# A change to a kernel

A Trainium2 kernel in Tile. Each change is traced through the code before it is run; then its result is given, and at the end why.

## The inputs

From the reference program:

~~~python
D_MODEL = 1024
BATCH = 1
SEQ = 1024
DEPTH = 2
GRID_W = 64
CTX_LEN = 256
HY_CH = 512
HY_ORDER = 2
HY_EMB = 33
HY_BANDS = (HY_EMB - 1) // 2
HY_FFN = 64
HY_SHORT = 3
HY_DECAY_MIN = math.log(100.0) / 1.5
HY_DECAY_MAX = math.log(100.0) / 0.3
NA_HEADS = 8
NA_HD = 64
NA_WIN_R = 8
NA_WIN_C = 16
NA_QCB = 16
NA_KCB = 32
MLA_HEADS = 8
MLA_Q_RANK = 384
MLA_KV_RANK = 256
MLA_NOPE = 64
MLA_ROPE = 32
MLA_V = 96
ROPE_THETA = 10000.0
Q_BLOCK = 128
FN_CH = 256
FN_GROUPS = 4
FN_GD = FN_CH // FN_GROUPS
D_FF = 4 * D_MODEL
N_EVEN = (DEPTH + 1) // 2
N_ODD = DEPTH // 2
ALPHA = (2.0 * DEPTH) ** 0.25
OUT_SCALE = (8.0 * DEPTH) ** -0.25
LN_EPS = 1e-5
kernel_name = 'hybrid_hyena_natten_mla_fnet_dit'
~~~

The reference program's inputs, by name, type and shape:

~~~text
x: float32 [1, 1024, 1024]
c: float32 [1, 1024]
ctx: float32 [1, 256, 1024]
c_ctx: float32 [1024]
mod_w: float32 [2, 1024, 6144]
mod_b: float32 [2, 6144]
ln_g: float32 [2, 2, 1024]
ln_b: float32 [2, 2, 1024]
mlp_w1: float32 [2, 1024, 4096]
mlp_w2: float32 [2, 4096, 1024]
ab_w_in: float32 [1, 1024, 3072]
ab_w_out: float32 [1, 1024, 1024]
hy_conv_w: float32 [1, 3, 1536]
hy_w1: float32 [1, 33, 64]
hy_b1: float32 [1, 64]
hy_freq: float32 [1, 64]
hy_w2: float32 [1, 64, 64]
hy_b2: float32 [1, 64]
hy_w3: float32 [1, 64, 2048]
hy_log_decay: float32 [1, 2048]
hy_skip: float32 [1, 2, 512]
na_rpb: float32 [1, 8, 15, 31]
cd_w_in: float32 [1, 1024, 928]
cd_w_out: float32 [1, 1024, 1024]
mla_q_norm: float32 [1, 384]
mla_w_uq: float32 [1, 384, 768]
mla_kv_norm: float32 [1, 256]
mla_w_ukv: float32 [1, 256, 1280]
fn_norm_g: float32 [1, 256]
fn_norm_b: float32 [1, 256]
~~~

## The kernel

This version passes the check below. Parts that the changes do not touch are left out, as marked.

~~~python
import math
from contextlib import ExitStack
import numpy as np
import concourse.bass as bass
import concourse.tile as tile
from concourse import mybir
from concourse.masks import make_identity
F32 = mybir.dt.float32
F32R = mybir.dt.float32r
AF = mybir.ActivationFunctionType
ALU = mybir.AluOpType
AX = mybir.AxisListType
PSUM = bass.MemoryType.PSUM
DRAM = bass.MemoryType.DRAM
D = 1024
L = 1024
LC = 256
T = L + LC
NTT = T // 128
KT = D // 128
FF = 4096
HY = 512
NH = 8
# ... lines 24 to 94 left out
    for nm, n, r in (("l", L, 4), ("c", LC, 2)):
# ... lines 96 to 110 left out
def split(k, src, hi, lo, eng=None):
# ... lines 112 to 114 left out
def mm3(k, out, lh, ll, rh, rl, start, stop):
    t = k.nc.tensor
    t.matmul(out, lh, rh, start=start, stop=False)
    t.matmul(out, lh, rl, start=False, stop=False)
    t.matmul(out, ll, rh, start=False, stop=stop)
# ... lines 120 to 143 left out
    for kt in range(KT):
        ps = ps_pool.tile([128, 512], F32, tag=ps_tag, name="tr_ps")
# ... lines 146 to 153 left out
def setup(k, es):
    nc, tc = k.nc, k.tc
    c = es.enter_context(tc.tile_pool(name="const", bufs=1))
    dr = es.enter_context(tc.tile_pool(name="scratch", bufs=1, space=DRAM))
    k.cpool = c
    k.ident = c.tile([128, 128], F32, name="ident")
# ... lines 160 to 167 left out
    k.yab = dr.tile([D, T], F32, name="yab")
    k.ycd = dr.tile([D, L], F32, name="ycd")
# ... lines 170 to 175 left out
def vectors(k):
    nc, tc = k.nc, k.tc
    with tc.tile_pool(name="vecp", bufs=1) as vp, tc.tile_pool(name="vecps", bufs=1, space=PSUM) as pp:
# ... lines 179 to 199 left out
        nc.vector.reciprocal(out=e, in_=e)
        nc.vector.tensor_tensor(out=k.silu.rearrange("p k c -> p c k"), in0=cv.rearrange("p (c k) -> p c k", c=2), in1=e.rearrange("p (c k) -> p c k", c=2), op=ALU.mult)
def mod_chunk(k, l, j, wp, pp, tag):
    nc = k.nc
    ps = pp.tile([128, 512], F32, tag=tag, name="mod_ps")
    for q in range(4):
        w = wp.tile([128, KT, 256], F32, tag="modw", name="modw")
        c0 = j * 1024 + q * 256
# ... lines 208 to 213 left out
    bias = k.modb[l][:, j * 8:(j + 1) * 8].unsqueeze(2).to_broadcast([128, 8, 2])
# ... lines 215 to 229 left out
        ps = pp.tile([128, 512], F32, tag=tag, name="gate_ps")
# ... lines 231 to 239 left out
def load_tables(k, pool, names):
    nc = k.nc
    out = {}
    for nm in names:
        pair = []
        for part in "hl":
            src = k.consts[nm + part]
# ... lines 247 to 251 left out
        out[nm] = pair
    return out
def sine(k, pool, ps, n, fr, fb, out):
# ... lines 255 to 262 left out
    nc.vector.tensor_scalar(out=a, in0=ps, scalar1=fr, scalar2=fb, op0=ALU.mult, op1=ALU.add)
    nc.vector.tensor_scalar(out=q, in0=a, scalar1=1.0 / (2 * math.pi), scalar2=magic, op0=ALU.mult, op1=ALU.add)
    nc.vector.tensor_scalar(out=q, in0=q, scalar1=magic, scalar2=None, op0=ALU.subtract)
    for cc in (c1, c2, c3):
        nc.vector.scalar_tensor_tensor(out=a, in0=q, scalar=-cc, in1=a, op0=ALU.mult, op1=ALU.add)
    nc.vector.tensor_scalar(out=a, in0=a, scalar1=3.1415925, scalar2=-3.1415925, op0=ALU.min, op1=ALU.max)
    nc.scalar.activation(out=out, in_=a, func=AF.Sin)
# ... lines 270 to 276 stand in the diff
        tab = load_tables(k, cp, ("fwl", "fwc"))
        w1 = cp.tile([33, 64], F32, name="f_w1")
        w2 = cp.tile([64, 64], F32, name="f_w2")
        nc.sync.dma_start(out=w1, in_=k.hy_w1[0])
        nc.sync.dma_start(out=w2, in_=k.hy_w2[0])
        zf = cp.tile([33, T], F32, name="f_zf")
        nc.sync.dma_start(out=zf[:, :L], in_=k.consts["zfl"])
        nc.sync.dma_start(out=zf[:, L:], in_=k.consts["zfc"])
        col = cp.tile([64, 3], F32, name="f_col")
        for i, a in enumerate((k.hy_freq, k.hy_b1, k.hy_b2)):
            nc.sync.dma_start(out=col[:, i:i + 1], in_=a.rearrange("o n -> n o"))
        fb = cp.tile([64, 2], F32, name="f_fb")
        nc.vector.tensor_scalar(out=fb, in0=col[:, 1:3], scalar1=col[:, 0:1], scalar2=None, op0=ALU.mult)
        hid = cp.tile([64, T], F32, name="f_hid")
        hid2 = cp.tile([128, T], F32R, name="f_hid2")
        tmp = cp.tile([64, T], F32, name="f_hid2f")
# ... lines 293 to 305 left out
        for o in range(2):
            for c in range(2):
                w3 = wk.tile([128, 2, 256], F32, tag="f_w3", name="f_w3")
                src = k.hy_w3[0].rearrange("k (o f c m) -> k o f c m", o=2, f=2, c=2)[:, o, :, c, :]
# ... lines 310 to 338 left out
                def dft(nm, kt, r, n_p, base, re_of, ps):
                    th, tl = tab[nm]
# ... lines 341 to 345 left out
                def pair(nm, kt, r0, r1, n_p, base, re_of):
# ... lines 347 to 350 left out
                    sb = wk.tile([128, 512], F32, tag="f_sb", name="f_sb")
                    nc.scalar.copy(sb, b)
                    return a, sb
                for kt in range(2):
# ... lines 355 to 357 left out
                    a, sb = pair("fwl", kt, 0, 2, 2, 0, 0)
# ... lines 359 to 362 left out
                    a, sb = pair("fwl", kt, 1, 3, 2, 0, 0)
# ... lines 364 to 367 left out
                    a, sb = pair("fwl", kt, 1, 3, 2, 0, 1)
# ... lines 369 to 376 left out
                a, sb = pair("fwc", 0, 0, 1, 1, 8, 0)
# ... lines 378 to 405 left out
def rpb_table(k):
    nc, tc = k.nc, k.tc
    with tc.tile_pool(name="rp_p", bufs=1) as pool:
# ... lines 409 to 418 left out
def project(k, pj, wh, wl, s, n):
    ps = pj.tile([128, 512], F32, tag="pj", name="pj")
    for kt in range(KT):
        mm3(k, ps[:, :n], wh[:, kt, :], wl[:, kt, :], k.hh[:, kt, s:s + n], k.hl[:, kt, s:s + n], kt == 0, kt == KT - 1)
    return ps
# ... lines 424 to 430 stand in the diff
            wh, wl = w_piece(k, hw, k.ab_w_in[0], j * 128, 128, "hw")
            u = up.tile([128, T], F32, tag="u", name="u")
            ul = u[:, :L].rearrange("p (r row b c) -> p r row b c", r=4, row=16, b=8)
            for s, n in SPANS:
                ps = project(k, pj, wh, wl, s, n)
                if s < L:
                    b0 = s // 128
                    nc.scalar.copy(ul[:, :, :, b0:b0 + 4, :].rearrange("p r row b c -> p b row c r"), ps.rearrange("p (b row c r) -> p b row c r", b=4, row=16, c=2))
                else:
                    nc.scalar.copy(u[:, L:], ps[:, :n])
            v = up.tile([128, T], F32, tag="uv", name="uv")
            w = [k.convw[:, i * 12 + j:i * 12 + j + 1] for i in range(3)]
            nc.scalar.activation(out=v, in_=u, func=AF.Copy, scale=w[1])
            def acc(dst, src, wt):
                nc.vector.scalar_tensor_tensor(out=dst, in0=src, scalar=wt, in1=dst, op0=ALU.mult, op1=ALU.add)
            for base, R, n in ((0, 4, 256), (L, 2, 128)):
                a, b_ = u[:, base:base + R * n], v[:, base:base + R * n]
                acc(b_[:, n:], a[:, :(R - 1) * n], w[0])
                acc(b_[:, 1:n], a[:, (R - 1) * n:R * n - 1], w[0])
                acc(b_[:, :(R - 1) * n], a[:, n:], w[2])
                acc(b_[:, (R - 1) * n:R * n - 1], a[:, 1:n], w[2])
            nc.sync.dma_start(out=k.uh[j * 128:(j + 1) * 128, :], in_=v)
            if extra:
                l, c = extra.pop(0)
                mod_chunk(k, l, c, mw, mp, "mod")
def attention_ab(k):
# ... lines 457 to 468 stand in the diff
        nc.sync.dma_start(out=masks, in_=k.consts["namask"])
        def piece(c0):
            raw = wr.tile([128, KT, 128], F32, tag="wr", name="n_wraw")
            nc.sync.dma_start(out=raw, in_=w_in[:, c0:c0 + 128].rearrange("(k p) m -> p k m", p=128))
            h = wp.tile([128, KT, 128], F32R, tag="wh", name="n_wh")
            l_ = wp.tile([128, KT, 128], F32R, tag="wl", name="n_wl")
            split(k, raw, h, l_)
            return h, l_
        bufs = {}
        def project_qkv(p):
            wh, wl = piece(1536 + p * 128)
            qh = qp.tile([128, T], F32R, tag="qh", name="qh")
            ql = qp.tile([128, T], F32R, tag="ql", name="ql")
            for s, n in SPANS:
                ps = project(k, pj, wh, wl, s, n)
                nc.scalar.activation(out=qh[:, s:s + n], in_=ps[:, :n], func=AF.Copy, scale=0.125)
                nc.vector.scalar_tensor_tensor(out=ql[:, s:s + n], in0=ps[:, :n], scalar=0.125, in1=qh[:, s:s + n], op0=ALU.mult, op1=ALU.subtract)
            wh, wl = piece(2048 + p * 128)
            kh = kp.tile([128, T], F32R, tag="kh", name="kh")
            kl = kp.tile([128, T], F32R, tag="kl", name="kl")
            for s, n in SPANS:
                ps = project(k, pj, wh, wl, s, n)
                nc.scalar.copy(kh[:, s:s + n], ps[:, :n])
                nc.vector.tensor_tensor(out=kl[:, s:s + n], in0=ps[:, :n], in1=kh[:, s:s + n], op=ALU.subtract)
            wh, wl = piece(2560 + p * 128)
            vh = vp.tile([128, NTT, 128], F32R, tag="vh", name="vh")
            vl = vp.tile([128, NTT, 128], F32R, tag="vl", name="vl")
            v = vt.tile([128, T], F32, tag="vt", name="vt")
            for s, n in SPANS:
                ps = project(k, pj, wh, wl, s, n)
                nc.scalar.copy(v[:, s:s + n], ps[:, :n])
                pt = pt_.tile([128, 512], F32, tag="pt", name="vpt")
                for i in range(n // 128):
                    nc.tensor.transpose(pt[:, i * 128:(i + 1) * 128], v[:, s + i * 128:s + (i + 1) * 128], k.ident)
                d = lambda a: a[:, s // 128:(s + n) // 128, :].rearrange("p a b -> p (a b)")
# ... lines 504 to 562 stand in the diff
                rp = rpp.tile([128, 384], F32, tag="rp", name="rp")
                nc.sync.dma_start(out=rp, in_=k.rpx[h])
                gs = []
                for v in range(3):
                    g = gp.tile([128, 3, 16, 8], F32, tag=f"g{v}", name=f"g{v}")
                    sh = "p (r d c) -> p d r c"
                    nc.gpsimd.tensor_tensor(out=g, in0=rp.rearrange(sh, r=16, d=3), in1=masks[:, v, :].rearrange(sh, r=16, d=3), op=ALU.add)
                    gs.append(g.rearrange("p d r c -> p (d r c)"))
                for half in range(2):
                    jobs = []
                    for b in range(half * 4, half * 4 + 4):
                        if b == 0:
                            jobs.append((0, (0, 1), gs[0][:, 128:384]))
                        elif b == 7:
                            jobs.append((7, (6, 7), gs[2][:, 0:256]))
                        else:
                            jobs.append((b, (b - 1, b, b + 1), gs[1]))
                    attend(p, e, jobs)
                attend(p, e, [(8, (), None), (9, (), None)])
        project_qkv(0)
        for p in range(4):
# ... lines 584 to 594 stand in the diff
        pi = P("h_pi", 4, space=PSUM)
        tab = load_tables(k, tb, ("fwl", "fwc", "ivl", "ivc"))
        def spectrum(o, c, kt, zh, zl):
            lat = kt < 2
            R, n_p, base, nm = (4, 2, 0, "fw" + "l") if lat else (2, 1, 8, "fw" + "c")
            kk = kt if lat else 0
            th, tl = tab[nm]
# ... lines 602 to 606 left out
            half = R // 2
            za = pz.tile([128, half * 512], F32, tag="pz", name="za", padded_shape=[128, 1024])
            zb = pz.tile([128, half * 512], F32, tag="pz", name="zb", padded_shape=[128, 1024])
            for r in range(R):
                z = (za if r < half else zb)[:, (r % half) * 512:(r % half + 1) * 512]
# ... lines 612 to 617 left out
            sb = wk.tile([128, 1024], F32, tag="sb", name="sb")
# ... lines 619 to 661 left out
            for r in range(R):
                vh = vp.tile([128, 2, 256], F32R, tag=f"vh{r}", name="vh")
                vl = vp.tile([128, 2, 256], F32R, tag=f"vl{r}", name="vl")
# ... lines 665 to 667 left out
        def conv(o, c, kts, nm, R, n_p, base, z, zh, zl, x, out):
            th, tl = tab[nm]
            per = 512 // n_p
            acc = {(j, r0): pi.tile([128, 512], F32, tag="pi", name="pi") for j in range(2) for r0 in range(0, R, per)}
            for ki, kt in enumerate(kts):
                vs = spectrum(o, c, kt, zh, zl)
# ... lines 674 to 687 left out
        for c in range(2):
# ... lines 689 to 695 left out
            for o in range(2):
                zh = zp.tile([128, NTT, 256], F32R, tag="zh", name="zh")
                zl = zp.tile([128, NTT, 256], F32R, tag="zl", name="zl")
                for g in range(0, NTT, 2):
# ... lines 700 to 703 left out
                    dh = zh[:, g:g + 2, :].rearrange("p a b -> p (a b)")
# ... lines 705 to 724 left out
def residual(k, t, ysrc, res, rows, pool, sm):
# ... lines 726 to 728 left out
    for h in range(2):
        s = slice(h * 512, (h + 1) * 512)
        nc.vector.tensor_tensor(out=a[:, s], in0=ysrc[h], in1=g[:, s], op=ALU.mult)
    nc.vector.scalar_tensor_tensor(out=a, in0=res, scalar=ALPHA, in1=a, op0=ALU.mult, op1=ALU.add)
    r, nb = ln_coef(k, sm, a)
    nc.scalar.activation(out=a, in_=a, func=AF.Identity, scale=r, bias=nb)
    nc.gpsimd.tensor_tensor(out=a, in0=a, in1=rows.lng, op=ALU.mult)
    nc.vector.tensor_tensor(out=a, in0=a, in1=rows.lnb, op=ALU.add)
    return a
def load_split_rows(k, dst_h, dst_l, src, raw_pool, tag):
    for kt in range(src.shape[0] // 128):
        raw = raw_pool.tile([128, D], F32, tag=tag, name="wrow")
        k.nc.sync.dma_start(out=raw, in_=src[kt * 128:(kt + 1) * 128, :])
        split(k, raw, dst_h[:, kt, :], dst_l[:, kt, :])
# ... lines 743 to 749 stand in the diff
        wh = wp.tile([128, KT, D], F32R, name="o_wh")
        wl = wp.tile([128, KT, D], F32R, name="o_wl")
        load_split_rows(k, wh, wl, w_out, wr, "o_raw")
        rows = residual_rows(k, rw, l, 0, 2, streams, pg, "pg")
        for t in tiles:
# ... lines 755 to 762 left out
            for h in range(2):
                ps = po.tile([128, 512], F32, tag="po", name="o_ps")
                s = slice(h * 512, (h + 1) * 512)
                for kt in range(KT):
                    mm3(k, ps, yh[:, kt, :], yl[:, kt, :], wh[:, kt, s], wl[:, kt, s], kt == 0, kt == KT - 1)
# ... lines 768 to 771 left out
def mlp_group(k, hi, lo, ntok, w1, w2, acc, p, fc):
# ... lines 773 to 810 left out
    def mm2(c):
        ah, al, wh, wl = state.pop(c)
        for t in range(nt):
            s = slice(t * 128, (t + 1) * 128)
            for o in range(2):
                e = slice(o * 512, (o + 1) * 512)
                ps = p.ps2.tile([128, 512], F32, tag="mm2", name="mm2")
                for j in range(fc):
                    mm3(k, ps, ah[j][:, s], al[j][:, s], wh[j][:, e], wl[j][:, e], j == 0, j == fc - 1)
                if c == 0:
                    nc.vector.tensor_copy(acc[t][:, e], ps)
                else:
                    nc.vector.tensor_tensor(out=acc[t][:, e], in0=ps, in1=acc[t][:, e], op=ALU.add)
    mm1(0)
    for c in range(nchunk):
        if c + 1 < nchunk:
            mm1(c + 1)
        mm2(c)
# ... lines 829 to 835 stand in the diff
        p.raw, p.w1, p.w2, p.a, p.r, tmp = P("m_raw", 3), P("m_w1", 2), P("m_w2", fc + 2), P("m_a", fc + 2), P("m_r", 2), P("m_tmp", 1)
        pt = P("m_pt", 2, space=PSUM)
        p.ps1, p.ps2 = P("m_p1", 3, space=PSUM), P("m_p2", 3, space=PSUM)
        scsh = [mod_sc_sh(k, l, 1, s, rw) for s in range(streams)]
        rows = residual_rows(k, rw, l, 1, 5, streams, pt, "pt")
        for g in groups:
            hi = hp.tile([128, KT, gmax * 128], F32R, tag="hi", name="m_hi")
            lo = hp.tile([128, KT, gmax * 128], F32R, tag="lo", name="m_lo")
            runs = []
            for t in g:
                s = 0 if t < 8 else 1
                if not runs or runs[-1][0] != s or len(runs[-1][1]) == 2:
                    runs.append((s, []))
                runs[-1][1].append(t)
            for s, ts_ in runs:
# ... lines 851 to 857 left out
                mod_transpose(k, xs, scsh[s][0], scsh[s][1], hi, lo, g.index(ts_[0]) * 128, pt, "pt", tmp)
            acc = [ap.tile([128, D], F32, tag=f"acc{i}", name="acc") for i in range(len(g))]
            mlp_group(k, hi, lo, len(g) * 128, k.mlp_w1[l], k.mlp_w2[l], acc, p, fc)
            for i, t in enumerate(g):
                x = xp.tile([128, D], F32, tag="mx", name="mres")
                nc.sync.dma_start(out=x, in_=src[t])
                a = residual(k, t, [acc[i][:, 0:512], acc[i][:, 512:1024]], x, rows, xp, sm)
                if dst is None:
                    nc.sync.dma_start(out=k.out[t], in_=a)
                else:
                    nc.sync.dma_start(out=dst[t], in_=a)
                    ln_coef(k, sm, a, *k.co[1, t])
def mixer_cd_in(k, keep):
    nc, tc = k.nc, k.tc
    tt = nc.vector.tensor_tensor
    k.cqh = keep.tile([128, 3, L], F32R, name="cqh")
    k.cql = keep.tile([128, 3, L], F32R, name="cql")
    k.ckh = keep.tile([128, 2, T], F32R, name="ckh")
# ... lines 876 to 882 stand in the diff
        N = 928
        wh = one.tile([128, KT, N], F32R, name="c_wh")
        wl = one.tile([128, KT, N], F32R, name="c_wl")
        for kt in range(KT):
            raw = wr.tile([128, N], F32, tag="c_raw", name="c_raw")
            nc.sync.dma_start(out=raw, in_=k.cd_w_in[0, kt * 128:(kt + 1) * 128, :])
            split(k, raw, wh[:, kt, :], wl[:, kt, :])
        gq = bcast_row(k, one, k.mla_q_norm[0], 384, "c_gq")
        gk = bcast_row(k, one, k.mla_kv_norm[0], 256, "c_gk")
        fg = bcast_row(k, one, k.fn_norm_g[0], 256, "c_fg")
        fb = bcast_row(k, one, k.fn_norm_b[0], 256, "c_fb")
        rope = one.tile([128, 8, 64], F32, name="c_rope")
        nc.sync.dma_start(out=rope, in_=k.consts["ropet"])
        bd = []
        for part in "hl":
            t_ = one.tile([128, 256], F32R, name=f"c_bd{part}")
            nc.gpsimd.dma_start(out=t_, in_=k.consts["bd" + part])
            bd.append(t_)
# ... lines 901 to 904 left out
        for t in range(NTT):
# ... lines 906 to 914 left out
                ps = pt.tile([128, 512], F32, tag="pt", name="c_pt")
# ... lines 916 to 929 left out
            ss = sm.tile([128, 2], F32, tag="ss", name="ss")
# ... lines 931 to 950 left out
            if lat:
                ps = pt.tile([128, 512], F32, tag="pt", name="c_ptq")
                for i in range(3):
                    nc.tensor.transpose(ps[:, i * 128:(i + 1) * 128], cn[:, i * 128:(i + 1) * 128], k.ident)
                src = ps[:, :384].rearrange("p (a b) -> p a b", a=3)
                nc.scalar.copy(k.cqh[:, :, ts_], src)
                tt(out=k.cql[:, :, ts_], in0=src, in1=k.cqh[:, :, ts_], op=ALU.subtract)
            ps = pt.tile([128, 512], F32, tag="pt", name="c_ptk")
# ... lines 959 to 961 left out
            src = ps[:, :256].rearrange("p (a b) -> p a b", a=2)
# ... lines 963 to 966 left out
            if lat:
# ... lines 968 to 977 left out
                tt(out=v3(fn), in0=v3(fn), in1=rf.unsqueeze(2).to_broadcast([128, 4, 64]), op=ALU.mult)
                tt(out=fn, in0=fn, in1=fg, op=ALU.mult)
                tt(out=fn, in0=fn, in1=fb, op=ALU.add)
                ps = pt.tile([128, 512], F32, tag="pt", name="c_ptf")
                for i in range(2):
                    nc.tensor.transpose(ps[:, i * 128:(i + 1) * 128], fn[:, i * 128:(i + 1) * 128], k.ident)
                vh = tmp.tile([128, 256], F32R, tag="fvh", name="fvh")
                vl = tmp.tile([128, 256], F32R, tag="fvl", name="fvl")
                nc.scalar.copy(vh, ps[:, :256])
                tt(out=vl, in0=ps[:, :256], in1=vh, op=ALU.subtract)
                ps = pu.tile([128, 512], F32, tag="pu", name="c_pab")
                for i in range(2):
                    s = slice(i * 128, (i + 1) * 128)
                    mm3(k, ps[:, i * 256:(i + 1) * 256], vh[:, s], vl[:, s], bd[0], bd[1], True, True)
                ab = tmp.tile([128, 2, 256], F32, tag="ab", name="c_ab")
                nc.scalar.copy(ab.rearrange("p c (i m) -> p c i m", i=2), ps.rearrange("p (i c m) -> p c i m", i=2, c=2))
                nc.sync.dma_start(out=k.fab[t], in_=ab.rearrange("p c m -> p (c m)"))
def fnet(k):
# ... lines 996 to 1002 stand in the diff
        acc = [[pf.tile([128, 512], F32, tag="pf", name="d_pf") for _ in range(2)] for _ in range(2)]
        pm = [pm_.tile([128, 2], F32, name=f"d_pm{i}") for i in range(2)]
        alt = one.tile([128, 8, 2], F32R, name="d_alt")
        nc.gpsimd.dma_start(out=alt, in_=k.consts["alt"].rearrange("(t p) c -> p t c", p=128))
        for t in range(8):
# ... lines 1008 to 1013 left out
            for part in "hl":
                c_ = cp.tile([128, 2, 512], F32R, tag="cs" + part, name="d_cs" + part)
                nc.gpsimd.dma_start(out=c_, in_=k.consts["cs" + part][t * 128:(t + 1) * 128])
                cs.append(c_)
            for i in range(2):
                s = slice(i * 128, (i + 1) * 128)
                for part, a in enumerate((abh, abl)):
                    nc.tensor.matmul(pm[i], a[:, 0, s], alt[:, t, :], start=t == 0 and part == 0, stop=t == 7 and part == 1)
                for ri in range(2):
                    mm3(k, acc[i][ri], abh[:, ri, s], abl[:, ri, s], cs[0][:, ri, :], cs[1][:, ri, :], t == 0, t == 7)
        for i in range(2):
            q = tmp.tile([128, 512], F32, tag="fq", name="d_q")
            nc.scalar.copy(q, acc[i][1])
            y = tmp.tile([128, L], F32, tag="fy", name="d_y")
# ... lines 1028 to 1030 left out
            tt(out=nat(0), in0=v8(acc[i][0]), in1=v8(q), op=ALU.subtract)
            tt(out=m[:, 0:512], in0=acc[i][0], in1=q, op=ALU.add)
            nc.vector.tensor_copy(m[:, 512:513], pm[i][:, 0:1])
            nc.vector.tensor_copy(nat(8), v8(m[:, 512:0:-1]))
            r0 = 768 + i * 128
            nc.sync.dma_start(out=k.ycd[r0:r0 + 128, :], in_=y)
def mla(k):
    nc, tc = k.nc, k.tc
# ... lines 1039 to 1046 stand in the diff
        ropef = one.tile([128, L], F32, name="a_rope")
        nc.sync.dma_start(out=ropef[64:128, :], in_=k.consts["ropef"])
        kbuf = [(one.tile([96, T], F32R, name=f"kTh{i}"), one.tile([96, T], F32R, name=f"kTl{i}")) for i in range(3)]
        for kh, kl in kbuf:
            nc.gpsimd.tensor_copy(kh[64:96, :], k.kpe[0][64:96, :])
# ... lines 1052 to 1058 stand in the diff
                nc.sync.dma_start(out=raw[:, kt], in_=ukv[:, kt, half * 4:half * 4 + 4, 64:160])
# ... lines 1060 to 1075 stand in the diff
                nc.sync.dma_start(out=raw[:, kt], in_=ukv[:, kt, 2 * p:2 * p + 2, 0:64])
            wh = wp.tile([128, 2, 128], F32R, tag="wkh", name="wkh")
            wl = wp.tile([128, 2, 128], F32R, tag="wkl", name="wkl")
            split(k, raw.rearrange("p k h m -> p k (h m)"), wh, wl)
            for s, n in SPANS:
                ps = pt_.tile([128, 512], F32, tag="pt", name="a_pk")
                for kt in range(2):
                    mm3(k, ps[:, :n], wh[:, kt, :], wl[:, kt, :], k.ckh[:, kt, s:s + n], k.ckl[:, kt, s:s + n], kt == 0, kt == 1)
                for e in range(2):
                    kh, kl = kbuf[(2 * p + e) % 3]
                    r = slice(e * 64, e * 64 + 64)
                    nc.scalar.copy(kh[0:64, s:s + n], ps[r, :n])
                    tt(out=kl[0:64, s:s + n], in0=ps[r, :n], in1=kh[0:64, s:s + n], op=ALU.subtract)
        def project_q(h):
            raw = wp.tile([128, 3, 96], F32, tag="wqr", name="wqr")
            nc.sync.dma_start(out=raw, in_=uq[:, :, h, :])
            wh = wp.tile([128, 3, 128], F32R, tag="wqh", name="wqh")
            wl = wp.tile([128, 3, 128], F32R, tag="wql", name="wql")
            split(k, raw, wh[:, :, 0:96], wl[:, :, 0:96])
            for w in (wh, wl):
                for g in range(2):
                    for i in range(2):
                        a, b = 96 + g * 16 + i * 8, 64 + g * 16 + (1 - i) * 8
                        nc.gpsimd.tensor_copy(w[:, :, a:a + 8], w[:, :, b:b + 8])
            qh = qp.tile([96, L], F32R, tag="qh", name="a_qh")
            ql = qp.tile([96, L], F32R, tag="ql", name="a_ql")
            for s in (0, 512):
                ps = pt_.tile([128, 512], F32, tag="pt", name="a_pq")
                for kt in range(3):
                    mm3(k, ps, wh[:, kt, :], wl[:, kt, :], k.cqh[:, kt, s:s + 512], k.cql[:, kt, s:s + 512], kt == 0, kt == 2)
                qf = qf_.tile([128, 512], F32, tag="qf", name="a_qf")
                qr = qf_.tile([128, 512], F32, tag="qr", name="a_qr")
                nc.scalar.copy(qf[0:64, :], ps[0:64, :])
                tt(out=qf[64:96, :], in0=ps[64:96, :], in1=ropef[64:96, s:s + 512], op=ALU.mult)
                tt(out=qr[64:96, :], in0=ps[96:128, :], in1=ropef[96:128, s:s + 512], op=ALU.mult)
                tt(out=qf[64:96, :], in0=qf[64:96, :], in1=qr[64:96, :], op=ALU.add)
                split(k, qf[0:96, :], qh[:, s:s + 512], ql[:, s:s + 512])
            return qh, ql
        def scores(h, q, qt):
            qh, ql = q
            kh, kl = kbuf[h % 3]
            qs = slice(qt * 128, (qt + 1) * 128)
            ss = []
            mx = sm.tile([128, 3], F32, tag="mx", name="a_mx")
            for i, (s, n) in enumerate(SPANS):
                ps = ps_.tile([128, 512], F32, tag="ps", name="a_s")
                mm3(k, ps[:, :n], qh[:, qs], ql[:, qs], kh[:, s:s + n], kl[:, s:s + n], True, True)
                nc.vector.reduce_max(out=mx[:, i:i + 1], in_=ps[:, :n], axis=AX.X)
                ss.append(ps)
            m = sm.tile([128, 1], F32, tag="m", name="a_m")
# ... lines 1126 to 1168 stand in the diff
    for n, a in args.items():
        setattr(k, n if n != "ctx" else "ctx_in", a)
    k.consts, k.out = consts, out
    nc = k.nc
    with ExitStack() as top:
        setup(k, top)
# ... lines 1175 to 1196 stand in the diff
        mixer_out(k, 1, k.ycd, k.cd_w_out[0], range(8), lambda d, t: nc.sync.dma_start(out=d, in_=k.xs[1][t]), k.xs[2], 1)
        mlp(k, 1, k.xs[2], ((0, 1, 2, 3), (4, 5, 6, 7)), None, 1, 4)
_INS = ["x", "c", "ctx", "c_ctx", "mod_w", "mod_b", "ln_g", "ln_b", "mlp_w1", "mlp_w2", "ab_w_in", "ab_w_out", "hy_conv_w", "hy_w1", "hy_b1", "hy_freq", "hy_w2", "hy_b2", "hy_w3", "hy_log_decay", "hy_skip", "na_rpb", "cd_w_in", "cd_w_out", "mla_q_norm", "mla_w_uq", "mla_kv_norm", "mla_w_ukv", "fn_norm_g", "fn_norm_b"]
def lay_out(name, a):
# ... lines 1201 to 1205 left out
def from_tiles(a):
    return np.ascontiguousarray(np.asarray(a).reshape(8, 16, 8, D).transpose(1, 0, 2, 3).reshape(1, L, D))
def kernel(**inputs):
# ... lines 1209 to 1216 left out
    for name, a in _constants().items():
        arrays["const_" + name] = a
        consts[name] = nc.dram_tensor("const_" + name, a.shape, F32, kind="ExternalInput").ap()
# ... lines 1220 to 1224 left out
~~~

## The check

Each version is built for the chip and then run in the instruction-level simulator with its race detector on. The run must end, and the outputs must be finite and agree with the reference within bounds. A version can fail by a data race, a semaphore race, a deadlock, NaN or inf, wrong values, a read of memory that it has not written, or a refusal by the build. The simulator fills memory that was never written with NaN and refuses most reads of bytes that still belong to an earlier tile. Tile gives a tile its slot at its first write; tiles of one tag take their slots in the order in which the code first writes them, while other ready work may be reordered; a deadlock over slots is found when the kernel is built. The race detector takes semaphore waits and drains, with what follows from them, as order. Queue order serves between TensorE's matmuls and transposes, except in the row-tile case below; on another engine it does not order a compute instruction's write after an earlier compute instruction's read, whatever the distance. It also counts as data races, when nothing orders them, two engines on one PSUM bank and 32-partition quadrant, reads included; two matmuls from different row tiles of one tiling mode into one bank and quadrant; and two Pool instructions in which different Q7 cores both read or both write the same 16 partitions, the cores being counted from each operand's start partition. A wait on an engine's compute instruction covers its earlier compute instructions. Most reads of SBUF or PSUM bytes last written under another tensor's name are refused, padding included.

## Change 1, to the kernel above

~~~diff
--- before.py
+++ after.py
@@ -270,7 +270,7 @@
 def filters(k, trp):
     nc, tc = k.nc, k.tc
     with ExitStack() as es:
-        P = lambda n, b, **kw: es.enter_context(tc.tile_pool(name=n, bufs=b, **kw))
+        P = lambda n, b, **kw: es.enter_context(tc.tile_pool(name=n, bufs=b, reuse_waits="tile", **kw))
         cp, wk, sdp = P("f_c", 1), P("f_w", 2), P("f_sd", 1)
         pz = P("f_pz", 4, space=PSUM)
         ph = P("f_ph", 1, space=PSUM)
@@ -424,7 +424,7 @@
 def hyena_in(k, extra):
     nc, tc = k.nc, k.tc
     with ExitStack() as es:
-        P = lambda n, b, **kw: es.enter_context(tc.tile_pool(name=n, bufs=b, **kw))
+        P = lambda n, b, **kw: es.enter_context(tc.tile_pool(name=n, bufs=b, reuse_waits="tile", **kw))
         hw, up, mw = P("u_w", 2), P("u_u", 2), P("u_mw", 2)
         pj, mp = P("u_pj", 4, space=PSUM), P("u_mp", 1, space=PSUM)
         for j in range(12):
@@ -457,12 +457,12 @@
     nc, tc = k.nc, k.tc
     w_in = k.ab_w_in[0]
     with ExitStack() as es:
-        P = lambda n, b, **kw: es.enter_context(tc.tile_pool(name=n, bufs=b, **kw))
+        P = lambda n, b, **kw: es.enter_context(tc.tile_pool(name=n, bufs=b, reuse_waits="tile", **kw))
         one, wr, wp = P("n_one", 1), P("n_wr", 1), P("n_w", 2)
         qp, kp, vp, vt = P("n_q", 2), P("n_k", 2), P("n_v", 2), P("n_vt", 1)
-        gp, sp, tp, sm, rpp = P("n_g", 1), P("n_s", 2), P("n_t", 2), P("n_sm", 4), P("n_rp", 2)
-        pj = P("n_pj", 2, space=PSUM)
-        ps_ = P("n_ps", 3, space=PSUM)
+        gp, sp, tp, sm, rpp = P("n_g", 1), P("n_s", 3), P("n_t", 2), P("n_sm", 6), P("n_rp", 2)
+        pj = P("n_pj", 1, space=PSUM)
+        ps_ = P("n_ps", 4, space=PSUM)
         pt_ = P("n_pt", 2, space=PSUM)
         po_ = P("n_po", 1, space=PSUM)
         masks = one.tile([128, 3, 384], F32, name="n_mask")
@@ -504,59 +504,73 @@
                 nc.scalar.copy(d(vh), pt[:, :n])
                 nc.vector.tensor_tensor(out=d(vl), in0=pt[:, :n], in1=d(vh), op=ALU.subtract)
             bufs[p] = (qh, ql, kh, kl, vh, vl)
+        def scores(p, e, job):
+            qt, keys, bias = job
+            qh, ql, kh, kl = bufs[p][:4]
+            hr = slice(e * 64, e * 64 + 64)
+            qs = slice(qt * 128, (qt + 1) * 128)
+            w = len(keys) * 128
+            s2 = ps_.tile([128, 512], F32, tag="ps", name="s2")
+            mm3(k, s2[:, :256], qh[hr, qs], ql[hr, qs], kh[hr, L:T], kl[hr, L:T], True, True)
+            m = sm.tile([128, 1], F32, tag="m", name="m")
+            nc.vector.reduce_max(out=m, in_=s2[:, :256], axis=AX.X)
+            p_ = sp.tile([128, 640], F32, tag="p", name="p")
+            acc = sm.tile([128, 2], F32, tag="acc", name="acc")
+            if w:
+                k0 = keys[0] * 128
+                s1 = ps_.tile([128, 512], F32, tag="ps", name="s1")
+                mm3(k, s1[:, :w], qh[hr, qs], ql[hr, qs], kh[hr, k0:k0 + w], kl[hr, k0:k0 + w], True, True)
+                sb = sp.tile([128, 384], F32, tag="sb", name="sb", bufs=2)
+                m2 = sm.tile([128, 1], F32, tag="m2", name="m2")
+                nc.vector.tensor_tensor_reduce(out=sb[:, :w], in0=s1[:, :w], in1=bias, scale=1.0, scalar=m, op0=ALU.add, op1=ALU.max, accum_out=m2)
+                m = m2
+            nm = sm.tile([128, 1], F32, tag="nm", name="nm")
+            nc.vector.tensor_scalar(out=nm, in0=m, scalar1=-1.0, scalar2=None, op0=ALU.mult)
+            if w:
+                nc.scalar.activation(out=p_[:, 256:256 + w], in_=sb[:, :w], func=AF.Exp, bias=nm, scale=1.0, accum_out=acc[:, 1:2])
+            nc.scalar.activation(out=p_[:, 0:256], in_=s2[:, :256], func=AF.Exp, bias=nm, scale=1.0, accum_out=acc[:, 0:1])
+            r = sm.tile([128, 1], F32, tag="r", name="r")
+            if w:
+                nc.vector.tensor_tensor(out=r, in0=acc[:, 0:1], in1=acc[:, 1:2], op=ALU.add)
+                nc.vector.reciprocal(out=r, in_=r)
+            else:
+                nc.vector.reciprocal(out=r, in_=acc[:, 0:1])
+            nc.gpsimd.tensor_scalar(out=p_[:, :256 + w], in0=p_[:, :256 + w], scalar1=r, scalar2=None, op0=ALU.mult)
+            return p_
+        outs = {}
+        def values(p, e, job, ji, nj, p_):
+            vh, vl = bufs[p][4:]
+            hr = slice(e * 64, e * 64 + 64)
+            if ji == 0:
+                outs[p, e] = (po_.tile([64, 512], F32, tag="po", name="po"), job[0])
+            po, q0 = outs[p, e]
+            kts = [8, 9] + list(job[1])
+            th = tp.tile([128, 5, 128], F32R, tag="th", name="th")
+            tl = tp.tile([128, 5, 128], F32R, tag="tl", name="tl")
+            for g0 in range(0, len(kts), 3):
+                g = kts[g0:g0 + 3]
+                pt = pt_.tile([128, 512], F32, tag="pt", name="pt")
+                for i in range(len(g)):
+                    nc.tensor.transpose(pt[:, i * 128:(i + 1) * 128], p_[:, (g0 + i) * 128:(g0 + i + 1) * 128], k.ident)
+                n = len(g) * 128
+                dh = th[:, g0:g0 + len(g), :].rearrange("p a b -> p (a b)")
+                nc.scalar.copy(dh, pt[:, :n])
+                nc.vector.tensor_tensor(out=tl[:, g0:g0 + len(g), :].rearrange("p a b -> p (a b)"), in0=pt[:, :n], in1=dh, op=ALU.subtract)
+            for i, kt in enumerate(kts):
+                mm3(k, po[:, ji * 128:(ji + 1) * 128], vh[:, kt, hr], vl[:, kt, hr], th[:, i, :], tl[:, i, :], i == 0, i == len(kts) - 1)
+            if ji == nj - 1:
+                n = nj * 128
+                ob = sp.tile([64, 512], F32, tag="ob", name="ob", bufs=1)
+                nc.scalar.copy(ob[:, :n], po[:, :n])
+                hrow = HY + (2 * p + e) * 64
+                nc.sync.dma_start(out=k.yab[hrow:hrow + 64, q0 * 128:q0 * 128 + n], in_=ob[:, :n])
+        pend = []
         def attend(p, e, jobs):
-            qh, ql, kh, kl, vh, vl = bufs[p]
-            hr = slice(e * 64, e * 64 + 64)
-            po = po_.tile([64, 512], F32, tag="po", name="po")
-            for ji, (qt, keys, bias) in enumerate(jobs):
-                qs = slice(qt * 128, (qt + 1) * 128)
-                w = len(keys) * 128
-                s2 = ps_.tile([128, 512], F32, tag="ps", name="s2")
-                mm3(k, s2[:, :256], qh[hr, qs], ql[hr, qs], kh[hr, L:T], kl[hr, L:T], True, True)
-                m = sm.tile([128, 1], F32, tag="m", name="m")
-                nc.vector.reduce_max(out=m, in_=s2[:, :256], axis=AX.X)
-                p_ = sp.tile([128, 640], F32, tag="p", name="p")
-                acc = sm.tile([128, 2], F32, tag="acc", name="acc")
-                if w:
-                    k0 = keys[0] * 128
-                    s1 = ps_.tile([128, 512], F32, tag="ps", name="s1")
-                    mm3(k, s1[:, :w], qh[hr, qs], ql[hr, qs], kh[hr, k0:k0 + w], kl[hr, k0:k0 + w], True, True)
-                    sb = sp.tile([128, 384], F32, tag="sb", name="sb")
-                    m2 = sm.tile([128, 1], F32, tag="m2", name="m2")
-                    nc.vector.tensor_tensor_reduce(out=sb[:, :w], in0=s1[:, :w], in1=bias, scale=1.0, scalar=m, op0=ALU.add, op1=ALU.max, accum_out=m2)
-                    m = m2
-                nm = sm.tile([128, 1], F32, tag="nm", name="nm")
-                nc.vector.tensor_scalar(out=nm, in0=m, scalar1=-1.0, scalar2=None, op0=ALU.mult)
-                if w:
-                    nc.scalar.activation(out=p_[:, 256:256 + w], in_=sb[:, :w], func=AF.Exp, bias=nm, scale=1.0, accum_out=acc[:, 1:2])
-                nc.scalar.activation(out=p_[:, 0:256], in_=s2[:, :256], func=AF.Exp, bias=nm, scale=1.0, accum_out=acc[:, 0:1])
-                r = sm.tile([128, 1], F32, tag="r", name="r")
-                if w:
-                    nc.vector.tensor_tensor(out=r, in0=acc[:, 0:1], in1=acc[:, 1:2], op=ALU.add)
-                    nc.vector.reciprocal(out=r, in_=r)
-                else:
-                    nc.vector.reciprocal(out=r, in_=acc[:, 0:1])
-                nc.gpsimd.tensor_scalar(out=p_[:, :256 + w], in0=p_[:, :256 + w], scalar1=r, scalar2=None, op0=ALU.mult)
-                kts = [8, 9] + list(keys)
-                th = tp.tile([128, 5, 128], F32R, tag="th", name="th")
-                tl = tp.tile([128, 5, 128], F32R, tag="tl", name="tl")
-                for g0 in range(0, len(kts), 3):
-                    g = kts[g0:g0 + 3]
-                    pt = pt_.tile([128, 512], F32, tag="pt", name="pt")
-                    for i in range(len(g)):
-                        nc.tensor.transpose(pt[:, i * 128:(i + 1) * 128], p_[:, (g0 + i) * 128:(g0 + i + 1) * 128], k.ident)
-                    n = len(g) * 128
-                    dh = th[:, g0:g0 + len(g), :].rearrange("p a b -> p (a b)")
-                    nc.scalar.copy(dh, pt[:, :n])
-                    nc.vector.tensor_tensor(out=tl[:, g0:g0 + len(g), :].rearrange("p a b -> p (a b)"), in0=pt[:, :n], in1=dh, op=ALU.subtract)
-                for i, kt in enumerate(kts):
-                    mm3(k, po[:, ji * 128:(ji + 1) * 128], vh[:, kt, hr], vl[:, kt, hr], th[:, i, :], tl[:, i, :], i == 0, i == len(kts) - 1)
-            n = len(jobs) * 128
-            ob = sp.tile([64, 512], F32, tag="ob", name="ob", bufs=1)
-            nc.scalar.copy(ob[:, :n], po[:, :n])
-            hrow = HY + (2 * p + e) * 64
-            c0 = jobs[0][0] * 128
-            nc.sync.dma_start(out=k.yab[hrow:hrow + 64, c0:c0 + n], in_=ob[:, :n])
+            for ji, job in enumerate(jobs):
+                p_ = scores(p, e, job)
+                if len(pend) == 1:
+                    values(*pend.pop(0))
+                pend.append((p, e, job, ji, len(jobs), p_))
         def attention(p):
             for e in range(2):
                 h = 2 * p + e
@@ -584,11 +598,12 @@
             if p < 3:
                 project_qkv(p + 1)
             attention(p)
+        values(*pend.pop(0))
 def hyena_conv(k):
     nc, tc = k.nc, k.tc
     tt = nc.vector.tensor_tensor
     with ExitStack() as es:
-        P = lambda n, b, **kw: es.enter_context(tc.tile_pool(name=n, bufs=b, **kw))
+        P = lambda n, b, **kw: es.enter_context(tc.tile_pool(name=n, bufs=b, reuse_waits="tile", **kw))
         tb, xp, zp, wk, vp = P("h_tab", 1), P("h_x", 1), P("h_z", 1), P("h_w", 1), P("h_v", 1)
         cfp = P("h_cf", 2)
         pz = P("h_pz", 2, space=PSUM)
@@ -743,7 +758,7 @@
 def mixer_out(k, l, y, w_out, tiles, load_res, dst, streams):
     nc, tc = k.nc, k.tc
     with ExitStack() as es:
-        P = lambda n, b, **kw: es.enter_context(tc.tile_pool(name=n, bufs=b, **kw))
+        P = lambda n, b, **kw: es.enter_context(tc.tile_pool(name=n, bufs=b, reuse_waits="tile", **kw))
         wp, wr, yp, rp, rw, sm, rs = P("o_w", 1), P("o_wr", 3), P("o_y", 2), P("o_r", 3), P("o_rw", 1), P("o_sm", 4), P("o_rs", 3)
         po = P("o_ps", 6, space=PSUM)
         pg = P("o_pg", 2, space=PSUM)
@@ -829,7 +844,7 @@
 def mlp(k, l, src, groups, dst, streams, fc):
     nc, tc = k.nc, k.tc
     with ExitStack() as es:
-        P = lambda n, b, **kw: es.enter_context(tc.tile_pool(name=n, bufs=b, **kw))
+        P = lambda n, b, **kw: es.enter_context(tc.tile_pool(name=n, bufs=b, reuse_waits="tile", **kw))
         p = K()
         gmax = max(len(g) for g in groups)
         hp, ap, xp, rw, sm = P("m_h", 1), P("m_acc", 1), P("m_x", 4), P("m_rw", 1), P("m_sm", 4)
@@ -876,7 +891,7 @@
     k.ckl = keep.tile([128, 2, T], F32R, name="ckl")
     k.kpe = (keep.tile([96, T], F32R, name="kpeh"), keep.tile([96, T], F32R, name="kpel"))
     with ExitStack() as es:
-        P = lambda n, b, **kw: es.enter_context(tc.tile_pool(name=n, bufs=b, **kw))
+        P = lambda n, b, **kw: es.enter_context(tc.tile_pool(name=n, bufs=b, reuse_waits="tile", **kw))
         one, wr, xp, hp, up, sm, tmp = P("c_one", 1), P("c_wr", 2), P("c_x", 2), P("c_h", 2), P("c_u", 2), P("c_sm", 4), P("c_tmp", 2)
         pt = P("c_pt", 4, space=PSUM)
         pu = P("c_pu", 4, space=PSUM)
@@ -996,7 +1011,7 @@
     nc, tc = k.nc, k.tc
     tt = nc.vector.tensor_tensor
     with ExitStack() as es:
-        P = lambda n, b, **kw: es.enter_context(tc.tile_pool(name=n, bufs=b, **kw))
+        P = lambda n, b, **kw: es.enter_context(tc.tile_pool(name=n, bufs=b, reuse_waits="tile", **kw))
         one, cp, ap, tmp = P("d_one", 1), P("d_cs", 2), P("d_ab", 2), P("d_t", 2)
         pf = P("d_pf", 4, space=PSUM)
         pm_ = P("d_pm", 1, space=PSUM)
@@ -1039,8 +1054,8 @@
     tt = nc.vector.tensor_tensor
     scale = 96.0 ** -0.5
     with ExitStack() as es:
-        P = lambda n, b, **kw: es.enter_context(tc.tile_pool(name=n, bufs=b, **kw))
-        one, wr, wp, vp, qp, qf_, sp, tp, sm = P("a_one", 1), P("a_wr", 1), P("a_w", 1), P("a_v", 1), P("a_q", 2), P("a_qf", 1), P("a_s", 3), P("a_t", 8), P("a_sm", 6)
+        P = lambda n, b, **kw: es.enter_context(tc.tile_pool(name=n, bufs=b, reuse_waits="tile", **kw))
+        one, wr, wp, vp, qp, qf_, sp, tp, sm = P("a_one", 1), P("a_wr", 1), P("a_w", 1), P("a_v", 1), P("a_q", 2), P("a_qf", 1), P("a_s", 4), P("a_t", 4), P("a_sm", 6)
         ps_ = P("a_ps", 5, space=PSUM)
         pt_ = P("a_pt", 2, space=PSUM)
         po_ = P("a_po", 1, space=PSUM)
@@ -1052,7 +1067,11 @@
             nc.gpsimd.tensor_copy(kl[64:96, :], k.kpe[1][64:96, :])
         ukv = k.mla_w_ukv[0].rearrange("(k p) (h m) -> p k h m", p=128, h=NH)
         uq = k.mla_w_uq[0].rearrange("(k p) (h m) -> p k h m", p=128, h=NH)
-        vbuf = {}
+        vh = vp.tile([128, NTT, 4, 128], F32R, name="a_vh")
+        vl = vp.tile([128, NTT, 4, 128], F32R, name="a_vl")
+        for t in range(NTT):
+            nc.gpsimd.memset(vh[:, t, :, 96:128].bitcast(F32), 1.0)
+            nc.gpsimd.memset(vl[:, t, :, 96:128].bitcast(F32), 0.0)
         def project_v(half):
             raw = wr.tile([128, 2, 4, 96], F32, tag="wvr", name="wvr", bufs=1)
             for kt in range(2):
@@ -1060,16 +1079,14 @@
             wh = wr.tile([128, 2, 384], F32R, tag="wvh", name="wvh", bufs=1)
             wl = wr.tile([128, 2, 384], F32R, tag="wvl", name="wvl", bufs=1)
             split(k, raw.rearrange("p k h m -> p k (h m)"), wh, wl)
-            vh = vp.tile([128, NTT, 384], F32R, tag="vh", name="a_vh")
-            vl = vp.tile([128, NTT, 384], F32R, tag="vl", name="a_vl")
             for t in range(NTT):
                 ps = pt_.tile([128, 512], F32, tag="pt", name="a_pv")
                 s = slice(t * 128, (t + 1) * 128)
                 for kt in range(2):
                     mm3(k, ps[:, :384], k.ckh[:, kt, s], k.ckl[:, kt, s], wh[:, kt, :], wl[:, kt, :], kt == 0, kt == 1)
-                nc.scalar.copy(vh[:, t, :], ps[:, :384])
-                tt(out=vl[:, t, :], in0=ps[:, :384], in1=vh[:, t, :], op=ALU.subtract)
-            vbuf[half] = (vh, vl)
+                src = ps[:, :384].rearrange("p (h m) -> p h m", h=4)
+                nc.scalar.copy(vh[:, t, :, 0:96], src)
+                tt(out=vl[:, t, :, 0:96], in0=src, in1=vh[:, t, :, 0:96], op=ALU.subtract)
         def project_k(p):
             raw = wp.tile([128, 2, 2, 64], F32, tag="wkr", name="wkr")
             for kt in range(2):
@@ -1126,43 +1143,47 @@
             nc.vector.reduce_max(out=m, in_=mx, axis=AX.X)
             nc.vector.tensor_scalar(out=m, in0=m, scalar1=-scale, scalar2=None, op0=ALU.mult)
             p_ = sp.tile([128, T], F32, tag="p", name="a_p")
-            acc = sm.tile([128, 3], F32, tag="acc", name="a_acc")
             for i, (s, n) in enumerate(SPANS):
-                nc.scalar.activation(out=p_[:, s:s + n], in_=ss[i][:, :n], func=AF.Exp, bias=m, scale=scale, accum_out=acc[:, i:i + 1])
-            r = sm.tile([128, 1], F32, tag="r", name="a_r")
-            nc.vector.reduce_sum(out=r, in_=acc, axis=AX.X)
-            nc.vector.reciprocal(out=r, in_=r)
-            nc.gpsimd.tensor_scalar(out=p_, in0=p_, scalar1=r, scalar2=None, op0=ALU.mult)
+                nc.scalar.activation(out=p_[:, s:s + n], in_=ss[i][:, :n], func=AF.Exp, bias=m, scale=scale)
             return p_
-        def head(h):
-            vh, vl = vbuf[h // 4]
-            q = project_q(h)
-            vs = slice((h % 4) * 96, (h % 4) * 96 + 96)
+        def values(h, g, pr):
+            po = po_.tile([128, 512], F32, tag="po", name="a_po")
+            for kg in range(0, NTT, 2):
+                pt = pt_.tile([128, 512], F32, tag="pt", name="a_ptr")
+                for a in range(2):
+                    for i in range(2):
+                        nc.tensor.transpose(pt[:, (a * 2 + i) * 128:(a * 2 + i + 1) * 128], pr[i][:, (kg + a) * 128:(kg + a + 1) * 128], k.ident)
+                th = tp.tile([128, 512], F32R, tag="th", name="a_th")
+                tl = tp.tile([128, 512], F32R, tag="tl", name="a_tl")
+                nc.scalar.copy(th, pt)
+                tt(out=tl, in0=pt, in1=th, op=ALU.subtract)
+                for a in range(2):
+                    kt = kg + a
+                    s = slice(a * 256, (a + 1) * 256)
+                    mm3(k, po[:, :256], vh[:, kt, h % 4, :], vl[:, kt, h % 4, :], th[:, s], tl[:, s], kt == 0, kt == NTT - 1)
+            ob = qf_.tile([96, 256], F32, tag="ob", name="a_ob")
+            for i in range(3):
+                nc.vector.reciprocal(out=ob[i * 32:(i + 1) * 32, :], in_=po[96:128, :256])
+            tt(out=ob, in0=po[:96, :256], in1=ob, op=ALU.mult)
+            nc.sync.dma_start(out=k.ycd[h * 96:(h + 1) * 96, g * 256:(g + 1) * 256], in_=ob)
+        qs = {}
+        pend = None
+        project_v(0)
+        project_k(0)
+        qs[0] = project_q(0)
+        for h in range(NH):
             for g in range(4):
-                pr = [scores(h, q, g * 2 + i) for i in range(2)]
-                po = po_.tile([128, 512], F32, tag="po", name="a_po")
-                for kg in range(0, NTT, 2):
-                    pt = pt_.tile([128, 512], F32, tag="pt", name="a_ptr")
-                    for a in range(2):
-                        for i in range(2):
-                            nc.tensor.transpose(pt[:, (a * 2 + i) * 128:(a * 2 + i + 1) * 128], pr[i][:, (kg + a) * 128:(kg + a + 1) * 128], k.ident)
-                    th = tp.tile([128, 512], F32R, tag="th", name="a_th")
-                    tl = tp.tile([128, 512], F32R, tag="tl", name="a_tl")
-                    nc.scalar.copy(th, pt)
-                    tt(out=tl, in0=pt, in1=th, op=ALU.subtract)
-                    for a in range(2):
-                        kt = kg + a
-                        s = slice(a * 256, (a + 1) * 256)
-                        mm3(k, po[:96, :256], vh[:, kt, vs], vl[:, kt, vs], th[:, s], tl[:, s], kt == 0, kt == NTT - 1)
-                ob = qf_.tile([96, 256], F32, tag="ob", name="a_ob")
-                nc.scalar.copy(ob, po[:96, :256])
-                nc.sync.dma_start(out=k.ycd[h * 96:(h + 1) * 96, g * 256:(g + 1) * 256], in_=ob)
-        for h in range(NH):
-            if h % 4 == 0:
-                project_v(h // 4)
-            if h % 2 == 0:
-                project_k(h // 2)
-            head(h)
+                pr = [scores(h, qs[h], g * 2 + i) for i in range(2)]
+                if g == 1 and h + 1 < NH:
+                    if (h + 1) % 2 == 0:
+                        project_k((h + 1) // 2)
+                    qs[h + 1] = project_q(h + 1)
+                if pend:
+                    values(*pend)
+                if g == 0 and h == 4:
+                    project_v(1)
+                pend = (h, g, pr)
+        values(*pend)
 def program(tc, args, consts, out, upto=99):
     k = K()
     k.nc, k.tc = tc.nc, tc
@@ -1175,22 +1196,22 @@
         vectors(k)
         rpb_table(k)
         with ExitStack() as es:
-            P = lambda n, b, **kw: es.enter_context(tc.tile_pool(name=n, bufs=b, **kw))
+            P = lambda n, b, **kw: es.enter_context(tc.tile_pool(name=n, bufs=b, reuse_waits="tile", **kw))
             mw, mp = P("i_mw", 2), P("i_mod", 1, space=PSUM)
             for j in range(2):
                 mod_chunk(k, 0, j, mw, mp, "mod")
             k.scsh = [mod_sc_sh(k, 0, 0, s, k.cpool) for s in range(2)]
             filters(k, None)
-        with tc.tile_pool(name="hT", bufs=1) as hp:
+        with tc.tile_pool(name="hT", bufs=1, reuse_waits="tile") as hp:
             with ExitStack() as es:
-                P = lambda n, b, **kw: es.enter_context(tc.tile_pool(name=n, bufs=b, **kw))
+                P = lambda n, b, **kw: es.enter_context(tc.tile_pool(name=n, bufs=b, reuse_waits="tile", **kw))
                 ab_inputs(k, hp, P("i_sm", 4), P("i_x", 5), P("i_tr", 2, space=PSUM), P("i_tmp", 2))
             hyena_in(k, [(0, j) for j in range(2, 6)] + [(1, j) for j in range(6)])
             attention_ab(k)
         hyena_conv(k)
         mixer_out(k, 0, k.yab, k.ab_w_out[0], range(NTT), lambda d, t: load_tok(k, d, t), k.xs[0], 2)
         mlp(k, 0, k.xs[0], ((0, 1, 2, 3, 4), (5, 6, 7, 8, 9)), k.xs[1], 2, 2)
-        with tc.tile_pool(name="cdk", bufs=1) as keep:
+        with tc.tile_pool(name="cdk", bufs=1, reuse_waits="tile") as keep:
             mixer_cd_in(k, keep)
             fnet(k)
             mla(k)
~~~

### Trace

1. The diff in order.
 - `filters`, `hyena_in`, `attention_ab`, `hyena_conv`, `mixer_out`, `mlp`, `mixer_cd_in`, `fnet`, `mla`, `program`: pools gain `reuse_waits="tile"`.
 - `attention_ab` pools: `n_s` 2→3, `n_sm` 4→6, `n_pj` 2→1, `n_ps` 3→4, and `sb` keeps 2 by `bufs=2`. `n_q`, `n_k`, `n_v` stay at 2, `n_pt` at 2, `n_po` at 1.
 - `attend` is split into `scores` and `values`, with a `pend` list that delays `values` by one job. A final `values(*pend.pop(0))` follows the `p` loop.
 - `mla` pools: `a_s` 3→4, `a_t` 8→4.
 - `mla` V buffers: one `vh`/`vl` pair of shape `[128, NTT, 4, 128]`, with columns 96:128 set to 1.0 and 0.0.
 - `mla` normalisation moves to after the value product, and the group loop is delayed by one group.

2. PSUM totals. `attention_ab` has 1 + 4 + 2 + 1 = 8 banks, as before (2 + 3 + 2 + 1). `mla` has 5 + 2 + 1 = 8. Both fit the eight banks.

3. SBUF in `mla`. Each V tile goes from 10·384·4 = 15360 to 10·4·128·4 = 20480 bytes, so the pair adds 10240. Tag `p` adds 5120. Tags `th` and `tl` each lose 4·2048, which is 16384 less. The net is −1024 bytes, so this closes. In `attention_ab` one more `p` slot adds 2560 bytes and `n_sm` a few hundred. The `const` pool is partly left out, so no total can be formed there.

4. `attention_ab`, the delay inside one head. Does `p_` survive? Call 0 runs `scores`, finds `pend` empty and appends. Call 1 runs `scores`, then `values` for job 0. At most two `p` tiles are live, against three slots. `po` is created at `ji == 0` inside `values`, and `ob` reads it at `ji == nj - 1` before the next `values` creates another. Across `attend` calls the order of `values` is unchanged, so one `po` bank serves. Bias tiles `g{v}` have one slot each, but `scores` reads them and `values` does not, so head e+1 can rewrite them. This part closes.

5. The delay across `p`. What is pending when `attention(p)` returns? Its last call is `attend(p, 1, [(8, (), None), (9, (), None)])`. After job 9, `pend` holds `(p, 1, (9, (), None), 1, 2, p_)`. Its `values` will take `vh, vl = bufs[p][4:]` and read them in `mm3(k, po[...], vh[:, kt, hr], vl[:, kt, hr], ...)` for `kt` 8 and 9. The question is whether anything emitted before that call needs the same slots.

6. The `p` loop by hand.
 - Before the loop: `project_qkv(0)` takes slot A of tags `vh` and `vl`.
 - p = 0: `project_qkv(1)` takes slot B. `attention(0)` runs, leaving the job (0, 1, 9) pending, with V tile 0 still to be read.
 - p = 1: `project_qkv(2)` comes next in the code, before `attention(1)`. It creates a third `vh` from `vp = P("n_v", 2)`. Its first write is `nc.scalar.copy(d(vh), pt[:, :n])`, which needs slot A.
 - Slot A is released only after every accessor of V tile 0, and one accessor is the pending `values(0, 1, job 9)`. That call is made in `attention(1)`, after the first `scores(1, 0, ...)`.

 By itself this is only a wait on later-written work, and ready work may be reordered. Whether the later work can run must be followed.

7. Does the pending `values` need something held by `project_qkv(2)`? It begins with `pt = pt_.tile([128, 512], F32, tag="pt", name="pt")` and transposes into it. `project_qkv` uses `pt = pt_.tile([128, 512], F32, tag="pt", name="vpt")`, which is the same pool and tag with two slots.
 - Span 0 (s = 0, n = 512): `vpt` takes one `pt` slot when the transposes write it. Its readers are the copy into `vh`, which waits for slot A, and the subtract into `vl`, which needs its own slot A and reads the new `vh`. The bank stays held.
 - Span 512: the second `vpt` takes the other `pt` slot and is held the same way.
 - Span 1024 (n = 256): the third `vpt` finds no slot.
 - The `pt` of the pending `values` is written after these three in the code. Tiles of one tag are first written in that order, so it cannot overtake them. Even an overtake past the third would find both slots held.

8. The cycle in full: `vh` tile 2 waits for the release of `vh` tile 0. That release waits for the `mm3` of `values(0, 1, job 9)`. The `mm3` reads `th` and `tl`, filled from that call's `pt`. That `pt` waits for a `vpt` bank. The `vpt` banks wait for the copy into `vh` tile 2.
 Could another engine or queue open it? Every edge is a data dependence or a slot, so no engine choice helps. Could Q and K give slack? Outside `project_qkv(0)`, tiles `qh` and `kh` of p = 0 are read only by `scores`, all emitted in `attention(0)`, so they release. Only V is caught. In the old code `attend` did its value products before returning, so V tile 0 was finished when `project_qkv(2)` began.

9. `mla`, the same delay. At h = 4, g = 0 the order is two `scores`, `values(3, 3, pr)`, then `project_v(1)`, which rewrites the single V pair after its last first-half reader. `project_k((h + 1) // 2)` at odd h writes `kbuf` entries (h+1)%3 and (h+2)%3, never h%3. At h = 1 it writes 2 and 0 while head 1 reads entry 1. `qs` has two live tiles in two slots, and `p` has four in four. `project_q` and `project_k` share `pt` with `values`, but write no tile that the pending `values` reads. No cycle is here.

10. `mla`, the normaliser. Columns 96:128 of `vh` are 1.0 and of `vl` 0.0, so `po[96:128]` holds the sum of `th + tl` over 1280 keys. Three reciprocals copy it over partitions 0–95, and the product has one PSUM input, which the PSUM page of the Trainium skill allows. The maximum term is exp(0) = 1, so the sum cannot be zero. Columns 0:96 are written by `project_v(0)` before the first `values`. How the builder treats a bitcast F32 memset feeding an F32R matmul is not settled by the printed lines, nor is the meaning of `reuse_waits="tile"`. The Trainium skill does not say how such a memset is treated.

11. Weighing. The slot cycle at p = 1 follows from the printed counts (two `vh` slots, two `pt` slots, three `vpt` tiles) and holds on every schedule. It is found when slots are assigned at build. The bitcast memset, the new keyword and the SBUF growth in `attention_ab` are only possible faults. The forecast is a deadlock over `n_v` and `n_pt` slots, between `project_qkv(2)` and the value product left pending from `attention(0)`.

Verdict before the run: it deadlocks (chance of passing: 4 in 100).

### Result

The version deadlocked.

~~~text
DeadlockException: Deadlock detected!
Tile g1_6536 (needed by I-6537, InstTensorTensor from kernel.py::583) is waiting for a slot of tag 'g1' (without tag= or offset=, a tile's tag is its name) of pool 'n_g' (bufs=1); all of that tag's slots are held by g1_6062.
Tile g2_6538 (needed by I-6539, InstTensorTensor from kernel.py::583) is waiting for a slot of tag 'g2' (without tag= or offset=, a tile's tag is its name) of pool 'n_g' (bufs=1); all of that tag's slots are held by g2_6064.
Tile rp_7764 (needed by I-7765, InstDMACopy from kernel.py::578) is waiting for a slot of tag 'rp' (without tag= or offset=, a tile's tag is its name) of pool 'n_rp' (bufs=2); all of that tag's slots are held by rp_6532, rp_7290.
Tile g0_7292 (needed by I-7293, InstTensorTensor from kernel.py::583) is waiting for a slot of tag 'g0' (without tag= or offset=, a tile's tag is its name) of pool 'n_g' (bufs=1); all of that tag's slots are held by g0_6534.
Tile p_6159 (needed by I-6170, InstActivation from kernel.py::530) is waiting for a slot of tag 'p' (without tag= or offset=, a tile's tag is its name) of pool 'n_s' (bufs=3); all of that tag's slots are held by p_5752, p_6072, p_6111.
Tile s2_6309 (needed by I-6310, InstMatmult from kernel.py::117) is waiting for a slot of tag 'ps' of pool 'n_ps' (bufs=4); all of that tag's slots are held by s1_6263, s2_6153, s2_6204, s2_6255.
Tile sb_6267 (needed by I-6269, InstCustomDveAnt from kernel.py::525) is waiting for a slot of tag 'sb' (without tag= or offset=, a tile's tag is its name) of pool 'n_s' (bufs=2); all of that tag's slots are held by sb_6165, sb_6216.
Tile vh_5958 (needed by I-5992, InstTensorCopy from kernel.py::504) is waiting for a slot of tag 'vh' (without tag= or offset=, a tile's tag is its name) of pool 'n_v' (bufs=2); all of that tag's slots are held by vh_4458, vh_4742.
[cut]
~~~

## Trying a fix

Steps 6 to 8 found this fault: vh_5958 of project_qkv(2) waits on n_v (bufs=2), held by vh_4458 and vh_4742, while p_5752 is likely the pending job's. The message is cut before any pt line. The repair must emit that value product before the next project_qkv.

~~~diff
--- before.py
+++ after.py
@@ -599,5 +599,5 @@
                 project_qkv(p + 1)
             attention(p)
-        values(*pend.pop(0))
+            values(*pend.pop(0))
 def hyena_conv(k):
     nc, tc = k.nc, k.tc
~~~

Each p now ends with an empty pend, so every reader of V tile p-1 precedes project_qkv(p + 1), and the third vh can take its slot. The delay inside one p stays, with two p tiles live against three slots. No tile or byte is added. What remains is what the deadlock may have hidden: the bitcast memset in `mla` and the reciprocals from `po[96:128]`. These are possible faults, but none follows from the printed lines. Chance of passing: 86 in 100.

The patched version passed the check.

The run confirms that the slot cycle is gone and that no later fault shows in this check; the patched version was not run on a chip. The patch cures the fault. It gives up the delay at three boundaries between values of `p`. "The repair must emit that value product before the next project_qkv" is too strong: a third `n_v` slot would also break the cycle, at 10240 bytes per partition for the pair. SBUF has no room for it as the pools stand: those of `attention_ab` (123328 bytes per partition) and `k.hh` and `k.hl` beside them (81920) leave less than 8,000 of about 208 KiB, and it was not run.

## Why change 1 failed

Two rules given with the check decide the case: tiles of one tag are first written in code order, and a deadlock over slots is found at build. The second `pt` user, the pending value product, therefore cannot overtake the three `vpt` tiles written before it. The old `attend` finished its value products before returning, so the V tile was free of later readers when the next projection was written.

On a chip. The build stops while the instructions are being ordered, so no program exists and nothing reaches a chip.

The trace in hindsight. The forecast was right. Steps 5 to 8 decided it: the job left pending across `p`, the two `n_v` slots, and the two `pt` slots against three `vpt` tiles. The message confirms the `vh` wait and its two holders; the `pt` part of the cycle is not in the printed text. The three spans (512, 512, 256) rest on `SPANS`, whose definition is left out, but the three columns of `mx` and the lengths used elsewhere fit them. The net of −1024 bytes in step 3 is not exact: it leaves out the tags `acc` and `r`, which `mla` drops from `a_sm`, so the saving is somewhat larger and the step's conclusion stands.

The patched version keeps the bitcast memsets, `reuse_waits="tile"`, the `mla` rewrite and the larger `attention_ab` pools, and it passed. That settles the doubts of steps 3, 10 and 11 for this check.

To carry over. When a consumer is delayed by one job through a pending list, check at every point where new buffers of the next outer iteration are filled whether the job still pending reads the slot they need, and whether the filling code takes first, and holds, slots of any pool that the pending job must take to finish.
